# A change to a kernel

A Trainium2 kernel in raw Bass. Each change is traced through the code before it is run; then its result is given, and at the end why.

## The inputs

From the reference program:

~~~python
D_MODEL = 1024
BATCH = 1
SEQ = 2048
DEPTH = 1
CHUNK = 64
Q_BLOCK = 128
D_MIX = D_MODEL
GDN_HEADS = 4
GDN_HEAD_DIM = 128
GDN_WIDTH = GDN_HEADS * GDN_HEAD_DIM
FOX_HEADS = 8
FOX_HEAD_DIM = (D_MIX - GDN_WIDTH) // FOX_HEADS
FOX_WIDTH = FOX_HEADS * FOX_HEAD_DIM
CONV_K = 4
DEEP_ALPHA = (2.0 * DEPTH) ** 0.25
DEEP_BETA = (8.0 * DEPTH) ** -0.25
LN_EPS = 1e-5
NORM_EPS = 1e-6
IN_SIZES = (3 * GDN_WIDTH, GDN_WIDTH, GDN_HEADS, GDN_HEADS,
            FOX_WIDTH, FOX_WIDTH, FOX_WIDTH, FOX_WIDTH, FOX_HEADS)
IN_COLS = sum(IN_SIZES)
kernel_name = "hymba_gdn_fox_deepnorm_layer"
_drawn_inputs = setup_inputs
def setup_inputs(seed: int = 0) -> dict:
    key = jax.random.key(seed)
    ks = jax.random.split(key, 11)
    x = jax.random.normal(ks[0], (BATCH, SEQ, D_MODEL), jnp.float32)
    col_scale = np.concatenate([
        np.ones(2 * GDN_WIDTH), np.full(GDN_WIDTH, DEEP_BETA),
        np.ones(GDN_WIDTH + 2 * GDN_HEADS),
        np.ones(2 * FOX_WIDTH), np.full(FOX_WIDTH, DEEP_BETA),
        np.ones(FOX_WIDTH + FOX_HEADS)]).astype(np.float32)
    w_in = (jax.random.normal(ks[1], (DEPTH, D_MODEL, IN_COLS), jnp.float32)
            * (D_MODEL ** -0.5) * jnp.asarray(col_scale))
    conv_w = jax.random.normal(ks[2], (DEPTH, CONV_K, 3 * GDN_WIDTH), jnp.float32) * (CONV_K ** -0.5)
    a_log = jnp.log(jax.random.uniform(ks[3], (DEPTH, GDN_HEADS), jnp.float32, 1.0, 16.0))
    dt = jnp.exp(jax.random.uniform(ks[4], (DEPTH, GDN_HEADS), jnp.float32,
                                    float(np.log(1e-3)), float(np.log(1e-1))))
    dt_bias = dt + jnp.log(-jnp.expm1(-dt))
    gdn_norm_w = 1.0 + 0.1 * jax.random.normal(ks[5], (DEPTH, GDN_HEAD_DIM), jnp.float32)
    fox_f_bias = jax.random.uniform(ks[6], (DEPTH, FOX_HEADS), jnp.float32, 1.0, 4.0)
    w_out = (jax.random.normal(ks[7], (DEPTH, D_MIX, D_MODEL), jnp.float32)
             * (D_MIX ** -0.5) * DEEP_BETA)
    ln_g = 1.0 + 0.1 * jax.random.normal(ks[8], (DEPTH, D_MODEL), jnp.float32)
    ln_b = 0.1 * jax.random.normal(ks[9], (DEPTH, D_MODEL), jnp.float32)
    return {"x": x, "w_in": w_in, "conv_w": conv_w, "a_log": a_log, "dt_bias": dt_bias,
            "gdn_norm_w": gdn_norm_w, "fox_f_bias": fox_f_bias, "w_out": w_out,
            "ln_g": ln_g, "ln_b": ln_b}
def setup_inputs(seed=0):
    import zlib
    import numpy as np
    out = dict(_drawn_inputs(seed))
    spreads = {}
    factors = {'fox_f_bias': 127.24}
    for name, (base, spread) in spreads.items():
        noise = np.random.default_rng([zlib.crc32(name.encode()), seed]).standard_normal(out[name].shape)
        drawn = base * np.exp(spread * noise) if base else spread * noise
        out[name] = __import__('jax').numpy.asarray(drawn.astype(out[name].dtype))
    for name, factor in factors.items():
        out[name] = (out[name] * factor).astype(out[name].dtype)
    return out
~~~

## The kernel

This version passes the check below. Parts that the changes do not touch are left out, as marked.

~~~python
from contextlib import ExitStack
import numpy as np
import concourse.bass as bass
from concourse import mybir
F32 = mybir.dt.float32
F32R = mybir.dt.float32r
BF16 = mybir.dt.bfloat16
ALU = mybir.AluOpType
ACT = mybir.ActivationFunctionType
AX = mybir.AxisListType
P = 128
SEQ = 2048
D_MODEL = 1024
KT = D_MODEL // P
# ... lines 15 to 17 left out
GH, GD = 4, 128
FH, FD = 8, 64
CONV_K = 4
DEEP_ALPHA = 2.0 ** 0.25
# ... lines 22 to 37 left out
BLOCK = 512
PER = BLOCK // CHUNK
HALF = CHUNK // 2
ARENA = 11276
LATE = 8
XS = 4
ORDER = ([("gate", 0), ("za", 0), ("za", 1)] + [(kind, h) for h in range(GH) for kind in ("v", "k", "q")]
# ... lines 45 to 48 left out
W_OF = {"gate": lambda j: 0, "q": lambda j: 1 + j, "k": lambda j: 5 + j, "v": lambda j: 9 + j, "za": lambda j: 13 + j,
# ... lines 50 to 91 left out
def project(nc, io, scr):
    with ExitStack() as ctx:
        def sb(name, shape, dt=F32):
            return ctx.enter_context(nc.sbuf_tensor(name, shape, dt))
        taken = []
        def sem(name):
            taken.append(nc.alloc_semaphore(name=name))
            return taken[-1]
        def sems(name, n):
            return [sem(f"{name}{i}") for i in range(n)]
# ... lines 102 to 108 left out
        x_hi = sb("x_hi", [P, KT, SEQ], F32R)
        x_lo = sb("x_lo", [P, KT, SEQ], F32R)
        w_raw = sb("w_raw", [P, KT * P])
# ... lines 112 to 137 left out
        early = carve(A, [(f"xs{i}", SEQ) for i in range(XS)])
        xs = [early[f"xs{i}"] for i in range(XS)]
        gate = carve(A, [("y", SEQ), ("mag", SEQ), ("log", SEQ), ("mask", SEQ), ("neg", SEQ), ("sel", P)])
        pre = carve(A, [("u0", 516), ("u1", 516), ("u2", 516), ("res0", BLOCK), ("res1", BLOCK),
                        ("res2", BLOCK), ("sq", BLOCK), ("kn", BLOCK), ("vb", BLOCK), ("kend", BLOCK), ("kT", SEQ),
                        ("DT0", BLOCK), ("DT1", BLOCK), ("DT2", BLOCK), ("DTb", BLOCK),
                        ("grow0", BLOCK), ("grow1", BLOCK), ("brow0", BLOCK), ("brow1", BLOCK)])
# ... lines 145 to 149 left out
        res = [pre[f"res{i}"] for i in range(3)]
# ... lines 151 to 156 left out
        kT = pre["kT"].rearrange("p (b i t) -> p b i t", b=4, t=P)
        N3 = inv["N"].rearrange("p (s c) -> p s c", c=HALF)
        X3 = inv["X"].rearrange("p (c d) -> p c d", d=HALF)
        banks = [ctx.enter_context(nc.psum_tensor(f"bank{i}", [P, BLOCK], F32)) for i in range(8)]
        def four(i):
            return banks[i][:].rearrange("p (i t) -> p i t", t=P)
# ... lines 163 to 168 stand in the diff
             "gate_consts_landed", "gate_consts_set", "pads_set", "sel_zeroed"))
        bank_free = sems("bank_free", 8)
        ring_ready, ring_stored = sems("ring_ready", RING), sems("ring_stored", RING)
        z_tanh = sem("z_tanh")
        (gate_y, gate_mag, gate_exp, gate_ln, gate_log, gate_scaled, gate_mult_ready, scan_mask_set, gate_cum, neg_ready,
         beta_ready, gates_stored, cols_in_psum, cols_ready, gcol_ready, last_in_psum, kdec_arg, decays_ready) = (sem(n) for n in (
# ... lines 175 to 177 left out
        u_ready, tap_ready, conv_step, conv_ready, tanh_ready, res_ready = (
            sem(n) for n in ("u_ready", "tap_ready", "conv_step", "conv_ready", "tanh_ready", "res_ready"))
        (tv_done, vb_ready, sqk_ready, ssk_done, tk_done, kk_ready, rk_ready, kn_ready, tn_done, kT_ready, kend_ready,
         gap_ready, DT_ready, DTb_ready, sqq_ready, ssq_done, gq_done, qe_ready, LT_ready,
         intra_ready) = (sem(n) for n in (
# ... lines 183 to 185 left out
        grow_landed, brow_landed = sems("grow_landed", 2), sems("brow_landed", 2)
        stored = {n: sems(f"stored_{n}", 2) for n in ("vb", "kend", "LT")}
        q_stored = sems("stored_q", 3)
        intra_stored, cols_stored = sems("stored_intra", 3), sem("cols_stored")
        kT_stored = sems("stored_kT", 4)
        inv_landed, X_set, inv_mul, inv_add, XT_turned, inv_stored = (
            sem(n) for n in ("inv_landed", "X_set", "inv_mul", "inv_add", "XT_turned", "inv_stored"))
        feat_of = {"za": ZA_T, "zb": ZB_T, "fv": VB_T}
        RING_OF = {"vb": 0, "kend": 1, "LT": 2}
        def before_overwrite(eng, name, m):
            if m == 0:
                eng.wait_ge(ring_stored[RING_OF[name]], 32)
            if m >= 2:
                eng.wait_ge(stored[name][m % 2], 16 * (m // 2))
        def ring_free(eng, r):
# ... lines 201 to 204 left out
            for name, i in RING_OF.items():
                if r == 2 * RING + i:
                    eng.wait_ge(stored[name][0], 16 * 8)
        def ring_home(s, e):
            kind, j, b = what_of(s)
            cut = slice(b * BLOCK, (b + 1) * BLOCK)
            if kind in feat_of:
                return scr["feat"][feat_of[kind] + j][:, cut]
            return scr[{"fq": "q_", "fk": "k_"}[kind] + ("hi", "lo")[e]][j][:, cut]
        with nc.Block() as block:
# ... lines 215 to 233 stand in the diff
                sp.dma_start(gate_mult[DECAY:DECAY + GH, :], io["a_log"]).then_inc(gate_consts_landed, 16)
                for k in range(4, KT):
                    load_x(k)
                load_w(2)
                sp.dma_start(taps[:], io["taps"]).then_inc(taps_landed, 16)
                sp.dma_start(ident[:], io["ident"]).then_inc(consts_landed, 16)
                sp.dma_start(late[:], io["masks"][:, LATE, :]).then_inc(consts_landed, 16)
                def load_grow(m):
                    h, b = BLOCKS_M[m]
                    cut = slice(b * BLOCK, (b + 1) * BLOCK)
                    if m >= 2:
                        sp.wait_ge(gap_ready, 4 * (m - 1))
                    sp.dma_start(pre[f"grow{m % 2}"], scr["gates"][DECAY + h:DECAY + h + 1, cut].broadcast_to([P, BLOCK]))\
                      .then_inc(grow_landed[m % 2], 16)
                def load_brow(m):
                    h, b = BLOCKS_M[m]
                    cut = slice(b * BLOCK, (b + 1) * BLOCK)
                    if m >= 2:
                        sp.wait_ge(DTb_ready, m - 1)
                    sp.dma_start(pre[f"brow{m % 2}"], scr["gates"][BETA + h:BETA + h + 1, cut].broadcast_to([P, BLOCK]))\
# ... lines 254 to 258 left out
                for s in range(1, END):
                    if s % 4 == 3 and s > 4 and s // 4 + 2 < N_TILES:
                        load_w(s // 4 + 2)
# ... lines 262 to 293 left out
                    if s == INV_FIRST - 2:
                        for i in range(2):
                            for n in ("vb", "kend", "LT"):
                                sp.wait_ge(stored[n][i], 16 * 8)
# ... lines 298 to 303 left out
                        for hf in range(2):
                            cut = slice(hf * HALF, (hf + 1) * HALF)
                            for h in range(GH):
                                at = hf * HALF + h * NCH
                                sp.dma_start(N3[at:at + NCH], scr["g_LT"][:, cut, h, cut]).then_inc(inv_landed, 16)
                    if s == N_SLOTS - 8:
                        sp.wait_ge(XT_turned, 1)
                        for hf in range(2):
                            cut = slice(hf * HALF, (hf + 1) * HALF)
                            for h in range(GH):
                                at = hf * HALF + h * NCH
                                sp.dma_start(scr["g_XT"][:, cut, h, :], N3[at:at + NCH]).then_inc(inv_stored, 16)
# ... lines 316 to 324 left out
            def _(pe):
                def prepass(s, q):
                    for m, (h, b) in enumerate(BLOCKS_M):
                        sv, sk, sq_at = (SLOT_OF[kind, h, b] for kind in CONVS)
                        if q == 1 and s == sv + 2:
                            pe.wait_ge(res_ready, CONV_N[sv] + 1)
# ... lines 331 to 336 left out
                        if q == 1 and s == sk + 2:
# ... lines 338 to 344 left out
                            pe.wait_ge(res_ready, CONV_N[sk] + 1)
# ... lines 346 to 360 left out
                        if q == 0 and s == sq_at + 2:
                            pe.wait_ge(res_ready, CONV_N[sq_at] + 1)
# ... lines 363 to 368 left out
                            for i in range(PER):
                                q_i = res[CONV_N[sq_at] % 3][:, i * P:(i + 1) * P]
# ... lines 371 to 373 left out
                        if q == 1 and s == sq_at + 2:
# ... lines 375 to 378 left out
                            for i in range(PER):
                                mm = pe.matmul(banks[B_SS][:, PER + i:PER + i + 1], sq[:, i, :], ones[:], start=True, stop=True)
                            mm.then_inc(ssq_done, 1)
                def gate_columns(s, q):
                    if s == GATE_T_SLOT and q == 2:
                        pe.wait_ge(beta_ready, 1)
                        pe.wait_ge(consts_landed, 32)
                        for bk in range(4):
                            pe.wait_ge(bank_free[3 + bk], 1)
                            for i in range(4):
                                c = 4 * bk + i
                                mm = pe.transpose(banks[3 + bk][:, i * P:i * P + GATES], logs[0:GATES, c * P:(c + 1) * P],
                                                  ident[0:GATES, 0:GATES])
                            mm.then_inc(cols_in_psum, 1)
                    if s == GATE_T_SLOT + 2 and q == 2:
                        pe.wait_ge(gcol_ready, 2)
# ... lines 395 to 411 stand in the diff
                        if s < N_SLOTS:
                            if b == 0 and k % 4 == 0:
                                pe.wait_ge(w_split, 2 * i + k // 4 + 1)
                            if k == 0:
                                pe.wait_ge(bank_free[bank_of(s)], bank_uses(s))
                            for n, (w, x) in enumerate(((w_hi, x_hi), (w_hi, x_lo), (w_lo, x_hi))):
                                mm = pe.matmul(banks[bank_of(s)][:], w[:, i % 2, k * P:(k + 1) * P],
                                               x[:, k, b * BLOCK:(b + 1) * BLOCK],
                                               start=(k == 0 and n == 0), stop=(k == KT - 1 and n == 2))
                            if k == KT - 1:
                                mm.then_inc(projected, 1)
# ... lines 423 to 426 left out
            def _(pool):
# ... lines 428 to 435 left out
                def split(t):
                    par = t % 2
                    for part in range(2):
                        cut = slice(part * KT * P // 2, (part + 1) * KT * P // 2)
                        pool.wait_ge(w_hi_ready, 2 * t + part + 1)
                        pool.tensor_tensor(w_lo[:, par, cut], w_raw[:, cut], w_hi[:, par, cut].bitcast(F32), ALU.subtract)\
                            .then_inc(w_split, 1)
                split(0)
                split(1)
                pool.wait_ge(x_split, KT)
# ... lines 446 to 449 left out
                for s in range(1, END):
# ... lines 451 to 458 left out
                    for m, (h, b) in enumerate(BLOCKS_M):
# ... lines 460 to 465 left out
                        if s == sq_at + 2:
# ... lines 467 to 469 left out
                            pool.tensor_tensor(DTb[m % 2], DT[m % 3], brow[m % 2], ALU.mult).then_inc(DTb_ready, 1)
                    if s == INV_FIRST - 2:
                        for i in range(2):
                            for n in ("vb", "kend", "LT"):
                                pool.wait_ge(stored[n][i], 16 * 8)
# ... lines 475 to 479 left out
                        pool.wait_ge(ssq_done, 16)
                        pool.memset(inv["X"], 0.0).then_inc(X_set, 1)
                        pool.wait_ge(X_set, 1)
                        pool.memset(inv["X"][:, 0::HALF + 1], 1.0).then_inc(X_set, 1)
            @block.scalar
# ... lines 485 to 498 stand in the diff
                   .then_inc(gate_mult_ready, 1)
                high_part(2)
                act.wait_ge(gate_y, 4)
                act.activation(mag[0:GATES, :], y[0:GATES, :], ACT.Abs).then_inc(gate_mag, 1)
                act.wait_ge(gate_mag, 1)
# ... lines 504 to 511 left out
                def evac(s):
                    kind, j, b = what_of(s)
                    bank = banks[bank_of(s)]
                    r = RING_AT[s]
                    if kind != "gate":
                        act.wait_ge(projected, s + 1)
                    if kind in CONVS:
# ... lines 519 to 530 left out
                        act.wait_ge(res_ready, n)
                        act.activation(acc, bank[:], ACT.Copy, scale=taps[:, TAP_OF[kind] + j, 3:4]).then_inc(tap_ready, 1)
                        if b < 3:
                            if n > 0:
                                act.wait_ge(conv_ready, max(n - 2, 0) if b == 1 else n)
                            act.activation(u[1 + b % 2][:, 1:4], bank[:, BLOCK - 3:], ACT.Copy).then_inc(bank_free[bank_of(s)], 1)
                        else:
                            act.wait_ge(tap_ready, n + 1)
                            act.sem_inc(bank_free[bank_of(s)], 1)
# ... lines 540 to 546 left out
                    elif kind == "fv":
# ... lines 548 to 550 left out
                        act.sem_inc(bank_free[bank_of(s)], 1)
                for s in range(1, END):
# ... lines 553 to 561 left out
                    if s == GATE_T_SLOT + 3:
                        act.wait_ge(last_in_psum, 1)
                        act.activation(flat(elast), banks[6][:, 0:NCH * GH], ACT.Exp).then_inc(decays_ready, 1)
                        act.wait_ge(kdec_arg, 1)
                        act.activation(kdec[:], kdec[:], ACT.Exp).then_inc(decays_ready, 1)
                    for m, (h, b) in enumerate(BLOCKS_M):
                        sk, sq_at = SLOT_OF["k", h, b], SLOT_OF["q", h, b]
                        if s == sk + 2:
                            act.wait_ge(res_ready, CONV_N[sk] + 1)
# ... lines 571 to 574 left out
                            act.activation(flat(sq), res[CONV_N[sk] % 3], ACT.Square).then_inc(sqk_ready, 1)
                        if s == sk + 4:
# ... lines 577 to 580 left out
                            act.activation(flat(kT[:, b]), banks[B_TN][:], ACT.Copy).then_inc(kT_ready, 1)
                        if s == sq_at + 2:
                            act.wait_ge(res_ready, CONV_N[sq_at] + 1)
# ... lines 584 to 586 left out
                            act.activation(flat(sq), res[CONV_N[sq_at] % 3], ACT.Square).then_inc(sqq_ready, 1)
                    if is_conv(s - 1):
                        n = CONV_N[s - 1]
                        act.wait_ge(conv_ready, n + 1)
                        if n >= 3:
# ... lines 592 to 597 left out
                            else:
                                act.wait_ge(gq_done, m + 1)
                                act.wait_ge(q_stored[n % 3], 16 * sum(ORDER[t // 4][0] == "q" and CONV_N[t] % 3 == n % 3
                                                                      for t in CONV_SLOTS[:n]))
                        act.activation(res[n % 3], acc, ACT.Tanh, scale=0.5).then_inc(tanh_ready, 1)
# ... lines 603 to 618 left out
                            before_overwrite(act, "kend", m)
                            for i in range(PER):
                                act.activation(kend[m % 2][:, i, :], kn[:, i, :], ACT.Copy,
                                               scale=kdec[:, PER * b + i, h:h + 1]).then_inc(kend_ready, 1)
                    if s == INV_LAST + 1:
                        act.wait_ge(inv_add, INV_STEPS)
# ... lines 625 to 632 stand in the diff
                dve.wait_ge(x_split, KT)
                dve.memset(mask[0:GATES, :], 1.0).then_inc(scan_mask_set, 1)
                dve.wait_ge(scan_mask_set, 1)
                dve.memset(mask[DECAY:DECAY + GH, :].rearrange("p (c t) -> p c t", t=CHUNK)[:, :, 0:1], 0.0)\
                   .then_inc(scan_mask_set, 1)
                dve.wait_ge(gate_consts_set, 2)
                dve.wait_ge(gate_consts_landed, 48)
                for b in range(4):
                    dve.wait_ge(projected, b + 1)
                    dve.tensor_scalar(y[0:GATES, b * BLOCK:(b + 1) * BLOCK], banks[b][0:GATES, :], gate_bias[:], gate_sign[:],
                                      ALU.add, ALU.mult).then_inc(gate_y, 1)
                    dve.wait_ge(gate_y, b + 1)
                    dve.sem_inc(bank_free[b], 1)
                def gate_logs():
                    dve.wait_ge(gate_ln, 1)
                    dve.scalar_tensor_tensor(mag[0:GATES, :], y[0:GATES, :], 0.0, logs[0:GATES, :], ALU.min, ALU.subtract)\
                       .then_inc(gate_log, 1)
                def gate_scales():
                    dve.wait_ge(gate_log, 1)
                    dve.wait_ge(gate_mult_ready, 1)
                    dve.tensor_scalar(y[0:GATES, :], mag[0:GATES, :], gate_mult[:], None, ALU.mult).then_inc(gate_scaled, 1)
                def gate_scan():
                    dve.wait_ge(gate_scaled, 1)
                    dve.wait_ge(scan_mask_set, 2)
                    dve.tensor_tensor_scan(logs[0:GATES, :], mask[0:GATES, :], y[0:GATES, :], 0.0, ALU.mult, ALU.add)\
                       .then_inc(gate_cum, 1)
                def gate_columns():
                    dve.wait_ge(consts_landed, 32)
                    for bk in range(4):
                        dve.wait_ge(cols_in_psum, bk + 1)
                        src = banks[3 + bk][:].rearrange("p (c r) -> p c r", c=4)
                        cut = slice(4 * bk, 4 * bk + 4)
# ... lines 665 to 667 left out
                        dve.tensor_copy(gcol[:, cut, GH:], src[:, :, DECAY:DECAY + GH]).then_inc(cols_ready, 1)
                def gate_products():
                    dve.wait_ge(gcol_ready, 1)
                    dve.tensor_tensor(bexp, gexp, qe, ALU.mult).then_inc(gcol_ready, 1)
                def gate_decays():
                    dve.wait_ge(last_in_psum, 1)
                    dve.wait_ge(decays_ready, 1)
                    dve.tensor_tensor(kdec[:], banks[6][:, 0:NCH * GH].rearrange("p (c h) -> p c h", h=GH), gcol[:, :, GH:],
                                      ALU.subtract).then_inc(kdec_arg, 1)
                def z_product(s):
# ... lines 678 to 683 left out
                    dve.sem_inc(bank_free[bank_of(s)], 1)
                def low_part(s):
# ... lines 686 to 693 left out
                    dve.sem_inc(bank_free[bank_of(s)], 1)
# ... lines 695 to 710 left out
                def conv_end(s):
# ... lines 712 to 714 left out
                    dve.scalar_tensor_tensor(res[n % 3], res[n % 3], 1.0, acc, ALU.add, ALU.mult).then_inc(res_ready, 1)
                def before_conv(s):
                    for m, (h, b) in enumerate(BLOCKS_M):
                        sv, sk, sq_at = (SLOT_OF[kind, h, b] for kind in CONVS)
                        cut = slice(PER * b, PER * (b + 1))
                        if s == sv + 3:
                            dve.wait_ge(tv_done, m + 1)
                            before_overwrite(dve, "vb", m)
                            dve.tensor_tensor(vb[m % 2], four(B_VG), wide(gcol[:, cut, h], P), ALU.mult).then_inc(vb_ready, 1)
# ... lines 724 to 730 left out
                        if s == sq_at + 3:
                            dve.wait_ge(ssq_done, m + 1)
                            dve.tensor_scalar(qe[:, cut, h], banks[B_SS][:, PER:2 * PER], GD * NORM_EPS, 4 * GD * NORM_EPS ** 2,
                                              ALU.mult, ALU.add).then_inc(qe_ready, 1)
                def after_conv(s):
                    for m, (h, b) in enumerate(BLOCKS_M):
                        if s == SLOT_OF["k", h, b] + 2:
# ... lines 738 to 740 left out
                            dve.tensor_scalar(kk[:], banks[B_SS][:, 0:PER], 4 * NORM_EPS, None, ALU.add).then_inc(kk_ready, 1)
                        if s == SLOT_OF["q", h, b] + 2:
                            dve.wait_ge(gq_done, m + 1)
                            dve.wait_ge(DTb_ready, m + 1)
                            dve.scalar_tensor_tensor(DTb[m % 2], four(B_VG), -1.0, DTb[m % 2], ALU.mult, ALU.mult).then_inc(LT_ready, 1)
                            dve.tensor_tensor(DT[m % 3], four(B_KC), DT[m % 3], ALU.mult).then_inc(intra_ready, 1)
                def inverse(j):
                    rows, cols = INV_STEPS - j, j + 1
                    step = inv["tmp"][:, 0:rows * cols].rearrange("p (c d) -> p c d", d=cols)
# ... lines 750 to 754 left out
                    dve.tensor_tensor(step, N3[:, j, j + 1:].unsqueeze(2).broadcast_to([P, rows, cols]),
                                      X3[:, j:j + 1, 0:cols].broadcast_to([P, rows, cols]), ALU.mult).then_inc(inv_mul, 1)
                    dve.wait_ge(inv_mul, j + 1)
                    below = X3[:, j + 1:, 0:cols]
                    dve.tensor_tensor(below, below, step, ALU.add).then_inc(inv_add, 1)
# ... lines 760 to 802 left out
def first_unit(G):
    return UNITS.index((G // NB, G % NB, 0))
def last_unit(G):
    return first_unit(G) + 4 * (G % NB) + 3
def aux_items():
    at = {}
    def put(s, item):
        at.setdefault(max(s, -1), []).append(item)
    def slot_of(n):
        if n < 4:
            return -1
        if n < 12:
            return (n - 4) // 3
        if n < 24:
            return 3 + (n - 12) // 2
        return 9 + (n - 24) * 10 // 16 if n < 40 else n - LEAD
    for i in range(4):
        for b in range(4):
            put(2 * PER_HEAD * i - 36 + 5 * b if i else (-1, 2, 8, 18)[b], ("v", i, b))
    n = 0
    for G in range(N_GROUPS):
        g = G % NB
        for a in range(4):
# ... lines 826 to 832 stand in the diff
AUX_AT = aux_items()
AUX_AT[-1].sort(key=lambda item: ("max", "row", "v").index(item[0]))
AUX = [x for s in sorted(AUX_AT) for x in AUX_AT[s]]
AUX_INDEX = {x: n for n, x in enumerate(AUX)}
ROW_SLOT = {item[1]: s for s in AUX_AT for item in AUX_AT[s] if item[0] == "row"}
def unit(s):
# ... lines 839 to 841 left out
    return h, g, kb, off, d >= 0, slice(0 if d == 3 else P, 2 * P)
def mix(nc, io, scr):
    with ExitStack() as ctx:
        def sb(name, shape, dt=F32):
            return ctx.enter_context(nc.sbuf_tensor("m_" + name, shape, dt))
        def bank(name):
            return ctx.enter_context(nc.psum_tensor("m_" + name, [P, 512], F32))
        def sem(name):
            return ctx.enter_context(nc.semaphore("m_" + name))
        def sems(name, n):
            return [sem(f"{name}{i}") for i in range(n)]
# ... lines 853 to 890 left out
        S, R2, vn, o, osq, on = (sb(n, [P, GH, P]) for n in ("S", "R2", "vn", "o", "osq", "on"))
# ... lines 892 to 897 left out
        (consts_landed, forget_landed, cols_in_psum, fcol_ready, max_rows_set, q_rows_set, ones_set, consts_split,
         K_rows_set, ident_landed) = (sem(n) for n in (
             "consts_landed", "forget_landed", "cols_in_psum", "fcol_ready", "max_rows_set", "q_rows_set", "ones_set",
             "consts_split", "K_rows_set", "ident_landed"))
        K1_landed, K2_landed, Q_landed = sems("K1_landed", 2), sems("K2_landed", 2), sems("Q_landed", 4)
        QM_landed, zb_landed, yb_stored = sems("QM_landed", 2), sems("zb_landed", 2), sems("yb_stored", 2)
        (v_landed, aux_ready, aux_used, v_hi_ready, v_ready, mcol_ready, max_diag_ready, row_ready,
         scores_ready, p_ready, p_hi_ready, p_lo_ready, pv_done, den_ready, rcol_ready, rec_diag_ready, gated_ready,
         yb_ready) = (sem(n) for n in (
# ... lines 907 to 909 left out
        keep_landed, norm_landed, half_w_ready, S_zeroed, XT_zeroed, causal_ready = (sem(n) for n in (
            "keep_landed", "norm_landed", "half_w_ready", "S_zeroed", "XT_zeroed", "causal_ready"))
        chunk_landed, za_landed, ya_stored = sems("chunk_landed", 2), sems("za_landed", 2), sems("ya_stored", 2)
        (e1_done, T1_ready, e2_done, XT_ready, ks_done, R2_ready, vn_done, vn_ready, intra_masked, qs_done, qs_ready, o_done,
         o_ready, d_done, S_ready, osq_ready, so_sum, so_ready, ro_ready, on_ready, ty_done, ya_ready) = (sem(n) for n in (
# ... lines 915 to 925 left out
        with nc.Block() as block:
            @block.sync
            def _(sp):
# ... lines 929 to 934 left out
                def cut(G):
# ... lines 936 to 1014 left out
            def _(pe):
# ... lines 1016 to 1053 left out
                def scores(s):
                    h, g, kb, off, diagonal, cut = unit(s)
# ... lines 1056 to 1151 left out
            def _(act):
# ... lines 1153 to 1155 left out
                def chain(item, n):
# ... lines 1157 to 1165 left out
                    elif item == "QS":
# ... lines 1167 to 1170 left out
                        for h in range(GH):
                            last = act.activation(o[:, h, :], rb4[:, h, :], ACT.Copy, scale=gexp[:, n, h:h + 1])
# ... lines 1173 to 1246 left out
            def _(dve):
# ... lines 1248 to 1258 left out
                def do_aux(item):
# ... lines 1260 to 1264 left out
                    if kind == "v":
                        i, blk = what
                        cut = slice(blk * 4, blk * 4 + 4)
# ... lines 1268 to 1304 left out
                    else:
# ... lines 1306 to 1312 left out
                        dve.sem_inc(aux_used, 1)
                def finish(h, g):
# ... lines 1315 to 1321 left out
                    dve.tensor_tensor(gated[G % 2][:], pv[G % 2][0:FD, :], zb[G % 2][:], ALU.mult).then_inc(gated_ready, 1)
                def chain(item, n):
                    t = R[n % 2]
                    if item == "KS":
                        if n == 0:
                            dve.wait_ge(keep_landed, 16)
                            dve.wait_ge(norm_landed, 16)
                            dve.tensor_scalar(half_w[:], norm_w[:], 0.5, None, ALU.mult).then_inc(half_w_ready, 1)
                        dve.wait_ge(ks_done, n + 1)
                        for h in range(GH):
                            last = dve.scalar_tensor_tensor(R2[:, h, :], rb4[:, h, :], bexp[:, n, h:h + 1], t["vb"][:, h, :],
                                                            ALU.mult, ALU.add)
                        last.then_inc(R2_ready, 1)
                    elif item == "O":
                        dve.wait_ge(o_done, n + 1)
                        dve.tensor_tensor(o[:], rb4, o[:], ALU.add).then_inc(o_ready, 1)
                    elif item == "D":
                        dve.wait_ge(d_done, n + 1)
                        for h in range(GH):
                            last = dve.scalar_tensor_tensor(S[:, h, :], S[:, h, :], elast[:, n, h:h + 1], rb4[:, h, :],
                                                            ALU.mult, ALU.add)
                        last.then_inc(S_ready, 1)
                    elif item == "TY":
# ... lines 1345 to 1347 left out
                        dve.scalar_tensor_tensor(t["za"][:], rb4, half_w[:], t["za"][:], ALU.mult, ALU.mult).then_inc(ya_ready, 1)
                def sums(n):
# ... lines 1350 to 1353 left out
                    dve.scalar_tensor_tensor(so[:], so[:], 1.0 / GD, qe[:, n, :], ALU.mult, ALU.add).then_inc(so_ready, 1)
                def normed(n):
                    dve.wait_ge(ro_ready, n + 1)
                    done(dve, ty_done, n - 1)
                    dve.tensor_tensor(on[:], o[:], wide(ro[:], P), ALU.mult).then_inc(on_ready, 1)
                for item in AUX_AT[-1]:
                    if item[0] == "row":
                        dve.wait_ge(cols_in_psum, 1)
                        dve.tensor_scalar(fcol[:].rearrange("p h c -> p c h"), st[0][:, 0:NCH * FH].rearrange("p (c h) -> p c h", h=FH),
                                          -1.0, None, ALU.mult).then_inc(fcol_ready, 1)
                    do_aux(item)
                for s in range(END_SLOT + 1):
# ... lines 1366 to 1371 left out
                    for at, step in ((3, sums), (5, normed)):
                        item, n = CHUNK_AT.get(s - at, (None, 0))
                        if item == "O":
                            step(n)
def project_out(nc, io, scr, out):
    TILES = SEQ // P
    WIDE = 4
    with ExitStack() as ctx:
        def sb(name, shape, dt=F32):
            return ctx.enter_context(nc.sbuf_tensor("o_" + name, shape, dt))
        def sem(name):
            return ctx.enter_context(nc.semaphore("o_" + name))
        def sems(name, n):
            return [sem(f"{name}{i}") for i in range(n)]
        w_raw = [sb(f"w_raw{i}", [P, D_MODEL]) for i in range(KT)]
        w_hi = sb("w_hi", [P, KT, D_MODEL], F32R)
        w_lo = sb("w_lo", [P, KT, D_MODEL], F32R)
        ln_g, ln_b = sb("ln_g", [P, D_MODEL]), sb("ln_b", [P, D_MODEL])
        y = [sb(f"y{i}", [P, KT, P]) for i in range(2)]
        y_hi = [sb(f"y_hi{i}", [P, KT, P], F32R) for i in range(WIDE)]
        y_lo = [sb(f"y_lo{i}", [P, KT, P], F32R) for i in range(WIDE)]
        x = [sb(f"x{i}", [P, D_MODEL]) for i in range(2)]
        h = [sb(f"h{i}", [P, D_MODEL]) for i in range(2)]
        scaled = [sb(f"scaled{i}", [P, D_MODEL]) for i in range(2)]
        res = [sb(f"res{i}", [P, D_MODEL]) for i in range(2)]
        stats = sb("stats", [P, 2, 6])
        mv = sb("mv", [P, 2])
        rstd0, rstd = sb("rstd0", [P, 1]), sb("rstd", [P, 1])
        half = sb("half", [P, 1])
# ... lines 1401 to 1409 stand in the diff
        with nc.Block() as block:
            @block.sync
            def _(sp):
                def load_y(t):
                    if t >= 2:
                        sp.wait_ge(y_lo_ready, t - 1)
                    sp.dma_start(y[t % 2][:], mixed[t]).then_inc(y_landed[t % 2], 16)
                def load_x(t):
                    if t >= 2:
                        sp.wait_ge(h_ready, t - 1)
# ... lines 1420 to 1426 stand in the diff
                load_y(2)
                sp.dma_start(w_raw[3][:], io["w_out"][3]).then_inc(w_landed[3], 16)
                load_y(3)
                for k in (5, 7):
                    sp.dma_start(w_raw[k][:], io["w_out"][k]).then_inc(w_landed[k], 16)
                load_x(0)
                load_x(1)
                for t in range(4, TILES):
                    load_y(t)
                    load_x(t - 2)
                    if t >= 5:
                        store(t - 5)
                for t in range(TILES - 5, TILES):
                    if TILES > t + 3 >= TILES - 2:
# ... lines 1441 to 1466 stand in the diff
                    if k == KT - 1:
                        mm.then_inc(summed, 1)
                for k in range(KT):
                    pe.wait_ge(w_split, k + 1)
                    for t in range(WIDE):
                        if k == 0:
                            pe.wait_ge(y_lo_ready, t + 1)
                        step(t, k)
# ... lines 1475 to 1482 stand in the diff
                    act.dma_start(w_raw[k][:], io["w_out"][k]).then_inc(w_landed[k], 16)
                act.dma_start(ln_g[:], io["ln_g"].broadcast_to([P, D_MODEL])).then_inc(ln_landed, 16)
                act.dma_start(ln_b[:], io["ln_b"].broadcast_to([P, D_MODEL])).then_inc(ln_landed, 16)
                def high_y(t):
                    act.wait_ge(y_landed[t % 2], 16 * (t // 2 + 1))
                    if t >= WIDE:
                        act.wait_ge(summed, t - WIDE + 1)
                        act.wait_ge(y_lo_ready, t - WIDE + 1)
                    act.activation(y_hi[t % WIDE][:], y[t % 2][:], ACT.Copy).then_inc(y_hi_ready, 1)
                def high_w(k):
                    act.wait_ge(w_landed[k], 16)
                    act.activation(w_hi[:, k, :], w_raw[k][:], ACT.Copy).then_inc(w_hi_ready, 1)
                high_y(0)
                high_w(0)
                high_y(1)
                high_w(1)
                high_y(2)
                high_y(3)
                for k in range(2, KT):
# ... lines 1502 to 1507 stand in the diff
                    dve.wait_ge(y_hi_ready, t + 1)
                    if t >= WIDE:
                        dve.wait_ge(summed, t - WIDE + 1)
                    dve.tensor_tensor(y_lo[t % WIDE][:], y[t % 2][:], y_hi[t % WIDE][:].bitcast(F32), ALU.subtract)\
                       .then_inc(y_lo_ready, 1)
                def low_w(k):
                    dve.wait_ge(w_hi_ready, k + 1)
                    dve.tensor_tensor(w_lo[:, k, :], w_raw[k][:], w_hi[:, k, :].bitcast(F32), ALU.subtract)\
                       .then_inc(w_split, 1)
                low_y(0)
                low_w(0)
                low_y(1)
                low_w(1)
                low_y(2)
                low_y(3)
                for k in range(2, KT):
# ... lines 1524 to 1565 stand in the diff
    scr = {
        "feat": scratch("feat", (N_FEAT, P, SEQ)),
        "gates": scratch("gates", (GATES, SEQ)),
        "neg_cum": scratch("neg_cum", (FH, SEQ)),
        "mixT": scratch("mixT", (KT, P, SEQ)),
    }
    for n in ("q_hi", "q_lo", "k_hi", "k_lo"):
        scr[n] = scratch(n, (4, P, SEQ))
    project(nc, io, scr)
    mix(nc, io, scr)
    project_out(nc, io, scr, out)
def tiles_of(w, columns):
    return w[:, columns].reshape(KT, P, P).transpose(1, 0, 2).reshape(P, KT * P)
# ... lines 1579 to 1585 left out
def kernel(x, w_in, conv_w, a_log, dt_bias, gdn_norm_w, fox_f_bias, w_out, ln_g, ln_b):
# ... lines 1587 to 1592 left out
    gates = np.zeros((D_MODEL, P), w.dtype)
# ... lines 1594 to 1617 left out
    io = {n: nc.dram_tensor("in_" + n, a.shape, F32, kind="ExternalInput").ap() for n, a in arrays.items()}
# ... lines 1619 to 1622 left out
~~~

## The check

Each version is built for the chip and then run in the instruction-level simulator with its race detector on. The run must end, and the outputs must be finite and agree with the reference within bounds. A version can fail by a data race, a semaphore race, a deadlock, NaN or inf, wrong values, a read of memory that it has not written, or a refusal by the build. The simulator fills memory that was never written with NaN and refuses most reads of bytes that still belong to an earlier tile.

## Change 1, to the kernel above

~~~diff
--- before.py
+++ after.py
@@ -163,6 +163,7 @@
         acc = banks[7][:]
         B_VG, B_KC, B_SS, B_TN = 3, 4, 5, 6
         x_landed, w_landed = sems("x_landed", XS), sem("w_landed")
+        x0_split, x0_hi_ready, x0_landed, w0_landed = sem("x0_split"), sem("x0_hi_ready"), sems("x0_landed", 4), sems("w0_landed", 2)
         (x_hi_ready, x_split, w_hi_ready, w_split, projected, taps_landed, consts_landed, gate_consts_landed,
          gate_consts_set, pads_set, sel_zeroed) = (sem(n) for n in (
              "x_hi_ready", "x_split", "w_hi_ready", "w_split", "projected", "taps_landed", "consts_landed",
@@ -215,19 +216,21 @@
             @block.sync
             def _(sp):
                 def load_w(t):
-                    if t > 0:
-                        sp.wait_ge(w_split, 2 * t)
+                    sp.wait_ge(w_split, 2 * t)
                     sp.dma_start(w_raw[:], io["w"][W_OF[ORDER[t][0]](ORDER[t][1])]).then_inc(w_landed, 16)
                 def load_x(k):
                     if k >= XS:
                         sp.wait_ge(x_split, k - XS + 1)
                     sp.dma_start(xs[k % XS], io["xT"][k]).then_inc(x_landed[k % XS], 16)
-                load_w(0)
-                load_x(0)
-                load_x(1)
-                load_w(1)
-                load_x(2)
-                load_x(3)
+                first_w = io["w"][W_OF[ORDER[0][0]](ORDER[0][1])]
+                middle = KT * P // 2
+                sp.dma_start(w_raw[:, 0:middle], first_w[:, 0:middle]).then_inc(w0_landed[0], 16)
+                for b in range(4):
+                    cut = slice(b * BLOCK, (b + 1) * BLOCK)
+                    sp.dma_start(xs[0][:, cut], io["xT"][0][:, cut]).then_inc(x0_landed[b], 16)
+                sp.dma_start(w_raw[:, middle:], first_w[:, middle:]).then_inc(w0_landed[1], 16)
+                for k in range(1, XS):
+                    load_x(k)
                 sp.wait_ge(gate_consts_set, 2)
                 sp.dma_start(gate_bias[DECAY:DECAY + GH, :], io["dt_bias"]).then_inc(gate_consts_landed, 16)
                 sp.dma_start(gate_bias[FORGET:FORGET + FH, :], io["f_bias"]).then_inc(gate_consts_landed, 16)
@@ -395,17 +398,19 @@
                         pe.wait_ge(sel_zeroed, 2)
                         pe.matmul(banks[6][:, 0:NCH * GH].rearrange("p (c h) -> p c h", h=GH), sel,
                                   gcol[:, :, GH:], start=True, stop=True).then_inc(last_in_psum, 1)
-                for k in range(KT):
-                    pe.wait_ge(x_split, k + 1)
-                    for t in range(2):
-                        if k % 4 == 0:
-                            pe.wait_ge(w_split, 2 * t + k // 4 + 1)
+                for k, t in [(0, 0), (1, 0), (0, 1), (1, 1)] + [(k, t) for k in range(2, KT) for t in range(2)]:
+                    if k > 0:
+                        pe.wait_ge(x_split, k + 1)
+                    if k % 4 == 0:
+                        pe.wait_ge(w_split, 2 * t + k // 4 + 1)
+                    for b in range(4):
+                        if k == 0 and t == 0:
+                            pe.wait_ge(x0_split, b + 1)
                         for n, (w, x) in enumerate(((w_hi, x_hi), (w_hi, x_lo), (w_lo, x_hi))):
-                            for b in range(4):
-                                mm = pe.matmul(banks[4 * t + b][:], w[:, t, k * P:(k + 1) * P], x[:, k, b * BLOCK:(b + 1) * BLOCK],
-                                               start=(k == 0 and n == 0), stop=(k == KT - 1 and n == 2))
-                                if k == KT - 1 and n == 2:
-                                    mm.then_inc(projected, 1)
+                            mm = pe.matmul(banks[4 * t + b][:], w[:, t, k * P:(k + 1) * P], x[:, k, b * BLOCK:(b + 1) * BLOCK],
+                                           start=(k == 0 and n == 0), stop=(k == KT - 1 and n == 2))
+                        if k == KT - 1:
+                            mm.then_inc(projected, 1)
                 for s in range(FIRST, END):
                     i, b = divmod(s, 4)
                     for k in range(KT):
@@ -485,14 +490,16 @@
             def _(act):
                 def high_part(t):
                     par = t % 2
-                    act.wait_ge(w_landed, 16 * (t + 1))
                     if t >= 2:
                         act.wait_ge(projected, 4 * (t - 1))
                         act.wait_ge(w_split, 2 * (t - 1))
                     for part in range(2):
+                        act.wait_ge(*((w_landed, 16 * t) if t else (w0_landed[part], 16)))
                         cut = slice(part * KT * P // 2, (part + 1) * KT * P // 2)
                         act.activation(w_hi[:, par, cut], w_raw[:, cut], ACT.Copy).then_inc(w_hi_ready, 1)
                 high_part(0)
+                act.wait_ge(w_split, 2)
+                act.dma_start(w_raw[:], io["w"][W_OF[ORDER[1][0]](ORDER[1][1])]).then_inc(w_landed, 16)
                 high_part(1)
                 act.wait_ge(gate_consts_landed, 48)
                 act.activation(gate_mult[DECAY:DECAY + GH, :], gate_mult[DECAY:DECAY + GH, :], ACT.Exp)\
@@ -625,8 +632,17 @@
                         act.activation(N3, X3.rearrange("p c d -> p d c"), ACT.Copy).then_inc(XT_turned, 1)
             @block.vector
             def _(dve):
-                for k in range(KT):
-                    dve.wait_ge(x_landed[k % XS], 16 * (k // XS + 1))
+                for b in range(4):
+                    cut = slice(b * BLOCK, (b + 1) * BLOCK)
+                    dve.wait_ge(x0_landed[b], 16)
+                    dve.tensor_copy(x_hi[:, 0, cut], xs[0][:, cut]).then_inc(x0_hi_ready, 1)
+                    dve.wait_ge(x0_hi_ready, b + 1)
+                    dve.tensor_tensor(x_lo[:, 0, cut], xs[0][:, cut], x_hi[:, 0, cut].bitcast(F32), ALU.subtract).then_inc(x0_split, 1)
+                dve.wait_ge(x0_split, 4)
+                dve.sem_inc(x_hi_ready, 1)
+                dve.sem_inc(x_split, 1)
+                for k in range(1, KT):
+                    dve.wait_ge(x_landed[k % XS], 16 * (k // XS + 1 if k % XS else 1))
                     dve.tensor_copy(x_hi[:, k, :], xs[k % XS]).then_inc(x_hi_ready, 1)
                     dve.wait_ge(x_hi_ready, k + 1)
                     dve.tensor_tensor(x_lo[:, k, :], xs[k % XS], x_hi[:, k, :].bitcast(F32), ALU.subtract).then_inc(x_split, 1)
@@ -826,7 +842,7 @@
             for kb4 in range(g + 1):
                 put(slot_of(n), ("max", G, a, kb4))
                 n += 1
-        put(slot_of(n - 1) + 1 if G else -1, ("row", G))
+        put(min(slot_of(n - 1) + 2, first_unit(G) - 1) if G else -1, ("row", G))
         put(last_unit(G) + LAG + SUM_AFTER, ("sum", G))
         put(last_unit(G) + LAG + SCALE_AFTER, ("scale", G))
     return at
@@ -1401,9 +1417,9 @@
         banks = [ctx.enter_context(nc.psum_tensor(f"o_bank{i}", [P, D_MODEL], F32)) for i in range(WIDE)]
         w_landed, y_landed, x_landed, stored = sems("w_landed", KT), sems("y_landed", 2), sems("x_landed", 2), sems("stored", 2)
         (w_hi_ready, w_split, ln_landed, half_set, y_hi_ready, y_lo_ready, summed, h_ready, stats_ready, mv_ready, var_ready,
-         rstd_ready, normed, scaled_ready, res_ready) = (sem(n) for n in (
+         rstd_ready, centered, res_ready) = (sem(n) for n in (
              "w_hi_ready", "w_split", "ln_landed", "half_set", "y_hi_ready", "y_lo_ready", "summed", "h_ready", "stats_ready",
-             "mv_ready", "var_ready", "rstd_ready", "normed", "scaled_ready", "res_ready"))
+             "mv_ready", "var_ready", "rstd_ready", "centered", "res_ready"))
         mixed = scr["mixT"].rearrange("k p (n t) -> n p k t", t=P)
         x_rows = io["x"].rearrange("(n t) d -> n t d", t=P)
         out_rows = out.rearrange("(n t) d -> n t d", t=P)
@@ -1420,7 +1436,8 @@
                     sp.dma_start(x[t % 2][:], x_rows[t]).then_inc(x_landed[t % 2], 16)
                 def store(t):
                     sp.wait_ge(res_ready, t + 1)
-                    sp.dma_start(out_rows[t], res[t % 2][:]).then_inc(stored[t % 2], 16)
+                    cut = slice(0, 512 if t == TILES - 1 else D_MODEL)
+                    sp.dma_start(out_rows[t][:, cut], res[t % 2][:, cut]).then_inc(stored[t % 2], 16)
                 load_y(0)
                 load_y(1)
                 sp.dma_start(w_raw[1][:], io["w_out"][1]).then_inc(w_landed[1], 16)
@@ -1441,26 +1458,21 @@
                         load_x(t + 3)
                     store(t)
                 for i in range(2):
-                    sp.wait_ge(stored[i], 16 * TILES // 2)
+                    sp.wait_ge(stored[i], 16 * (TILES // 2 + i))
             @block.gpsimd
             def _(pool):
                 pool.memset(half[:], -0.5).then_inc(half_set, 1)
                 pool.wait_ge(half_set, 1)
-                pool.wait_ge(ln_landed, 32)
                 for t in range(TILES):
                     pool.wait_ge(var_ready, t + 1)
                     if t > 0:
-                        pool.wait_ge(normed, t)
+                        pool.wait_ge(res_ready, t)
                     pool.tensor_tensor(rstd[:], rstd0[:], half[:], ALU.pow).then_inc(rstd_ready, 1)
-                    pool.wait_ge(normed, t + 1)
-                    if t >= 2:
-                        pool.wait_ge(res_ready, t - 1)
-                    pool.tensor_tensor(scaled[t % 2][:], h[t % 2][:], ln_g[:], ALU.mult).then_inc(scaled_ready, 1)
             @block.tensor
             def _(pe):
-                def step(t, k):
+                def step(t, k, columns=(0, 1)):
                     for n, (a, b) in enumerate(((y_hi, w_hi), (y_hi, w_lo), (y_lo, w_hi))):
-                        for c in range(D_MODEL // 512):
+                        for c in columns:
                             cut = slice(c * 512, (c + 1) * 512)
                             mm = pe.matmul(banks[t % WIDE][:, cut], a[t % WIDE][:, k, :], b[:, k, cut],
                                            start=(k == 0 and n == 0), stop=(k == KT - 1 and n == 2))
@@ -1475,8 +1487,9 @@
                 for t in range(WIDE, TILES):
                     pe.wait_ge(y_lo_ready, t + 1)
                     pe.wait_ge(h_ready, t - WIDE + 1)
-                    for k in range(KT):
-                        step(t, k)
+                    for columns in ((0,), (1,)) if t == TILES - 1 else ((0, 1),):
+                        for k in range(KT):
+                            step(t, k, columns)
             @block.scalar
             def _(act):
                 for k in (0, 2, 4, 6):
@@ -1502,6 +1515,8 @@
                     high_w(k)
                 for t in range(WIDE, TILES):
                     high_y(t)
+                act.wait_ge(res_ready, TILES + 1)
+                act.dma_start(out_rows[TILES - 1][:, 512:], res[(TILES - 1) % 2][:, 512:]).then_inc(stored[(TILES - 1) % 2], 16)
             @block.vector
             def _(dve):
                 def low_y(t):
@@ -1524,42 +1539,50 @@
                     low_w(k)
                 def norm(t):
                     dve.wait_ge(x_landed[t % 2], 16 * (t // 2 + 1))
-                    dve.wait_ge(summed, t + 1)
                     if t >= 2:
-                        dve.wait_ge(scaled_ready, t - 1)
-                    dve.scalar_tensor_tensor(h[t % 2][:], x[t % 2][:], DEEP_ALPHA, banks[t % WIDE][:], ALU.mult, ALU.add)\
-                       .then_inc(h_ready, 1)
-                    dve.wait_ge(h_ready, t + 1)
-                    if t > 0:
-                        dve.wait_ge(mv_ready, t)
-                    dve.bn_stats(stats[:, 0, :], h[t % 2][:, 0:512])
-                    dve.bn_stats(stats[:, 1, :], h[t % 2][:, 512:]).then_inc(stats_ready, 1)
+                        dve.wait_ge(centered, t - 1)
+                    parts = 2 if t == TILES - 1 else 1
+                    for i in range(parts):
+                        cut = slice(i * 512, (i + 1) * 512) if parts == 2 else slice(0, D_MODEL)
+                        dve.wait_ge(summed, t + 1 + i)
+                        dve.scalar_tensor_tensor(h[t % 2][:, cut], x[t % 2][:, cut], DEEP_ALPHA, banks[t % WIDE][:, cut],
+                                                 ALU.mult, ALU.add).then_inc(h_ready, 1)
+                        dve.wait_ge(h_ready, t + 1 + i)
+                        if t > 0:
+                            dve.wait_ge(mv_ready, t)
+                        for c in range(2 * i // parts, 2 * (i + 1) // parts):
+                            last = dve.bn_stats(stats[:, c, :], h[t % 2][:, c * 512:(c + 1) * 512])
+                    last.then_inc(stats_ready, 1)
                     dve.wait_ge(stats_ready, t + 1)
                     if t > 0:
-                        dve.wait_ge(normed, t)
+                        dve.wait_ge(centered, t)
                     dve.bn_aggr(mv[:], stats[:]).then_inc(mv_ready, 1)
                     dve.wait_ge(mv_ready, t + 1)
                     if t > 0:
                         dve.wait_ge(rstd_ready, t)
                     dve.tensor_scalar(rstd0[:], mv[:, 1:2], LN_EPS, None, ALU.add).then_inc(var_ready, 1)
+                def center(t):
+                    if t >= 2:
+                        dve.wait_ge(res_ready, t - 1)
+                    dve.scalar_tensor_tensor(scaled[t % 2][:], h[t % 2][:], mv[:, 0:1], ln_g[:], ALU.subtract, ALU.mult)\
+                       .then_inc(centered, 1)
                 def finish(t):
+                    dve.wait_ge(centered, t + 1)
                     dve.wait_ge(rstd_ready, t + 1)
-                    dve.tensor_scalar(h[t % 2][:], h[t % 2][:], mv[:, 0:1], rstd[:], ALU.subtract, ALU.mult)\
-                       .then_inc(normed, 1)
-                def shifted(t):
-                    dve.wait_ge(scaled_ready, t + 1)
                     if t >= 2:
                         dve.wait_ge(stored[t % 2], 16 * (t // 2))
-                    dve.tensor_tensor(res[t % 2][:], scaled[t % 2][:], ln_b[:], ALU.add).then_inc(res_ready, 1)
+                    parts = 2 if t == TILES - 1 else 1
+                    for i in range(parts):
+                        cut = slice(i * 512, (i + 1) * 512) if parts == 2 else slice(0, D_MODEL)
+                        dve.scalar_tensor_tensor(res[t % 2][:, cut], scaled[t % 2][:, cut], rstd[:], ln_b[:, cut], ALU.mult, ALU.add)\
+                           .then_inc(res_ready, 1)
                 dve.wait_ge(ln_landed, 32)
                 for t in range(TILES):
                     norm(t)
+                    center(t)
                     if t + WIDE < TILES:
                         low_y(t + WIDE)
                     finish(t)
-                    if t > 0:
-                        shifted(t - 1)
-                shifted(TILES - 1)
 def build(nc, io, out):
     def scratch(name, shape, dt=F32):
         return nc.dram_tensor("dram_" + name, shape, dt).ap()
~~~

### Trace

1. The hunks, in order.
 - Project semaphores: adds x0_split, x0_hi_ready, x0_landed[4], w0_landed[2].
 - SP: weight tile 0 arrives in halves, x tile 0 in four 512-column pieces; load_w(1) leaves SP.
 - PE: new (k,t) order, with b outside n, over banks 0 to 7.
 - ACT: high_part waits per half and issues weight tile 1 itself.
 - DVE: x tile 0 is split in four, then sem_inc on x_hi_ready and x_split.
 - mix: the slot of the "row" item moves.
 - project_out: normed, scaled_ready and shifted are replaced by centered; Pool keeps only the pow; the last tile is computed and stored in halves.

2. x tile 0. For b=0..3, DVE waits x0_landed[b]>=16, writes x_hi[:,0,cut], waits x0_hi_ready>=b+1, then writes x_lo and increments x0_split. PE at (0,0) waits x0_split>=b+1 before reading that cut. At (0,1) no x wait runs, but PE has already passed x0_split>=4. Each piece has its own DMA semaphore, so the partial-count hazard of shared in-flight semaphores, which the Trainium skill describes for DMA, does not arise.

3. Could x_hi_ready or x_split be miscounted? After x0_split>=4, each receives 1 by sem_inc. k=1 then waits x_hi_ready>=2, which needs both the sem_inc and the copy. k=7 ends with x_split=8=KT, as the Pool and DVE waits want. load_x(4) waits x_split>=1, which comes after every read of xs[0].

4. The landed expression parses as (k//XS+1) if k%XS else 1. k=1,2,3 give 16 on slots 1 to 3. k=4 gives 16 on slot 0, its first DMA under x_landed[0]. k=5..7 give 32. All counts fit.

5. Weights. high_part(0) waits w0_landed[0], then w0_landed[1], at 16 each. Pool's split(0) waits w_hi_ready 1 and 2, so its w_raw reads follow the landings. Does ACT's DMA overwrite w_raw too early? It waits w_split>=2, meaning Pool has read both halves, and w_hi_ready 2 precedes that. high_part(1) waits w_landed>=16. SP's load_w(2) waits w_split>=4, so its increment follows that wait; high_part(2) waits 32. The two issuing queues never have w_landed increments in flight together.

6. PE order (0,0),(1,0),(0,1),(1,1),(2,0)... Tile 0 waits w_split 1 at k=0 and 2 at k=4; tile 1 waits 3 and 4. (1,0) wants x_split 2, and load_x(1) on SP has no wait before it. w_split 3 needs ACT's DMA, which needs only w_split 2. No cycle. Each bank has one group: start at k=0,n=0 and stop at k=7,n=2. `projected` gets 1..4 at (7,0) and 5..8 at (7,1), each on the n=2 matmul of its bank, so DVE's projected>=b+1 names bank b.

7. Operands: `first_w[:, 0:middle]` covers 512 of 1024 columns, matching w_raw. The four x cuts tile 2048. The eight new semaphores go through sem(), hence into `taken`; the visible count in project is under the 256 on the core, of which some are reserved.

8. mix row slot. Assuming UNITS runs in order (as last_unit suggests), first units are 0, 4, 12, 24, 40 and so on. G=1: the last max has n=11, slot 2; row at min(4,3)=3, unchanged. G=2: n=23, slot 8; row at min(10,11)=10, formerly 9. G=3: n=39, slot 18; row at min(20,23)=20, formerly 19. G=7: n=79, slot 79-LEAD; row at min(81-LEAD,63). The row stays at or after its last max if LEAD>=16. The old placement 80-LEAD being no later than slot 64 needs the same bound. LEAD itself is left out.

9. Does another item now fall between? max(3,...) n=24 and n=25 are both in slot 9, so they now precede row 2 in slot 10. If these maxima shared a buffer that row 2 still reads, the row would be wrong. The bodies of "max" and "row" in do_aux are left out, so the indexing by G is not visible. AUX and AUX_INDEX derive from the same table, as does ROW_SLOT, so engines following them stay consistent. This remains an open risk, not a finding.

10. project_out, norm(t). h[t%2] is rewritten after centered>=t-1, meaning center(t-2) is done. bn_aggr waits centered>=t before replacing mv, whose last reader is center(t-1). rstd0 waits rstd_ready>=t. Pool writes rstd after res_ready>=t, meaning finish(t-1) has read it. center(t) writes scaled[t%2] after res_ready>=t-1, covering finish(t-2). finish(t) waits centered>=t+1 and rstd_ready>=t+1. The algebra is ((h-mean)*ln_g)*rstd+ln_b, the same function. ln_landed>=32 still stands on DVE, the only engine that now reads ln_g and ln_b.

11. Last tile, t=15. PE runs columns (0,) for k=0..7, giving summed 16, then (1,), giving 17. DVE waits 16 and 17. Does reading half 0 collide with PE? banks[3] is [P,1024] fp32, 4096 bytes, so the halves are separate 2 KiB banks, and the Trainium skill's PSUM page counts collisions per bank and quadrant. h_ready becomes 16, 17, matching t+1+i. bn_stats runs c=0 then c=1 and stats_ready rises once to 16. In the other tiles range(0,2) matches the old pair.

12. Stores. finish(15) gives res_ready 16 and 17. SP stores columns 0:512 at 16; ACT stores 512: at 17. DVE's second write is disjoint from SP's read. stored[0] ends at 8*16=128 and stored[1] at 7*16+16+16=144=16*(8+1). finish(15) wanted 112, met only by tiles 1..13. The two closing DMAs share stored[1], yet the only wait over them demands the full total.

13. Is there a cycle now that finish(t) precedes norm(t+1)? SP at iteration t does load_x(t-2), needing h_ready t-3, that is norm(t-4), hence finish(t-5), which wants tile t-7 stored. SP has issued stores up to t-6. At the tail, load_x(15) needs norm(13), hence finish(12), hence tile 10, which is stored. low_y(t+4) needs load_y(t+4), preceded by store(t-2), whose finish has already run. It drains.

14. Weighing: all printed counts close. The riskiest new access is the overlap of DVE's half-0 read of banks[3] with PE's half-1 writes, closed by `dve.wait_ge(summed, t + 1 + i)` and the bank split. The row placement depends on hidden lines, and is the main reserve. The forecast is that the version passes.

Verdict before the run: it passes the check (chance of passing: 82 in 100).

### Result

The version passed the check. It also gave the right result on a Trainium2 chip.

## Why change 1 passed

A near version failed with a semaphore race:

~~~text
SemaphoreRace: Activation (I-5111) waits for semaphore $104 w_landed >= 16, which can be met by SP (I-52) (incremented it to 16) and also by SP (I-57) (incremented it to 32): on hardware the wait may pass after either.
~~~

From that version to this one:

~~~diff
--- before.py
+++ after.py
@@ -164,5 +164,5 @@
         B_VG, B_KC, B_SS, B_TN = 3, 4, 5, 6
         x_landed, w_landed = sems("x_landed", XS), sem("w_landed")
-        x0_split, x0_hi_ready = sem("x0_split"), sem("x0_hi_ready")
+        x0_split, x0_hi_ready, x0_landed, w0_landed = sem("x0_split"), sem("x0_hi_ready"), sems("x0_landed", 4), sems("w0_landed", 2)
         (x_hi_ready, x_split, w_hi_ready, w_split, projected, taps_landed, consts_landed, gate_consts_landed,
          gate_consts_set, pads_set, sel_zeroed) = (sem(n) for n in (
@@ -225,9 +225,9 @@
                 first_w = io["w"][W_OF[ORDER[0][0]](ORDER[0][1])]
                 middle = KT * P // 2
-                sp.dma_start(w_raw[:, 0:middle], first_w[:, 0:middle]).then_inc(w_landed, 16)
+                sp.dma_start(w_raw[:, 0:middle], first_w[:, 0:middle]).then_inc(w0_landed[0], 16)
                 for b in range(4):
                     cut = slice(b * BLOCK, (b + 1) * BLOCK)
-                    sp.dma_start(xs[0][:, cut], io["xT"][0][:, cut]).then_inc(x_landed[0], 16)
-                sp.dma_start(w_raw[:, middle:], first_w[:, middle:]).then_inc(w_landed, 16)
+                    sp.dma_start(xs[0][:, cut], io["xT"][0][:, cut]).then_inc(x0_landed[b], 16)
+                sp.dma_start(w_raw[:, middle:], first_w[:, middle:]).then_inc(w0_landed[1], 16)
                 for k in range(1, XS):
                     load_x(k)
@@ -495,5 +495,5 @@
                         act.wait_ge(w_split, 2 * (t - 1))
                     for part in range(2):
-                        act.wait_ge(w_landed, 16 * (t + 2 if t else part + 1))
+                        act.wait_ge(*((w_landed, 16 * t) if t else (w0_landed[part], 16)))
                         cut = slice(part * KT * P // 2, (part + 1) * KT * P // 2)
                         act.activation(w_hi[:, par, cut], w_raw[:, cut], ACT.Copy).then_inc(w_hi_ready, 1)
@@ -635,5 +635,5 @@
                 for b in range(4):
                     cut = slice(b * BLOCK, (b + 1) * BLOCK)
-                    dve.wait_ge(x_landed[0], 16 * (b + 1))
+                    dve.wait_ge(x0_landed[b], 16)
                     dve.tensor_copy(x_hi[:, 0, cut], xs[0][:, cut]).then_inc(x0_hi_ready, 1)
                     dve.wait_ge(x0_hi_ready, b + 1)
@@ -643,5 +643,5 @@
                 dve.sem_inc(x_split, 1)
                 for k in range(1, KT):
-                    dve.wait_ge(x_landed[k % XS], 16 * (k // XS + 1 + (3 if k == XS else 0)))
+                    dve.wait_ge(x_landed[k % XS], 16 * (k // XS + 1 if k % XS else 1))
                     dve.tensor_copy(x_hi[:, k, :], xs[k % XS]).then_inc(x_hi_ready, 1)
                     dve.wait_ge(x_hi_ready, k + 1)
~~~

The place most easily broken is the startup loads, where several DMAs are in flight at once. SP issues the first weight half, four pieces of x tile 0 and the second half with no wait between them.

ACT must know that the first half is in before it copies it to `w_hi`. In the near version both halves incremented `w_landed`, and ACT waited for `w_landed` >= 16. The message says that wait can be met by SP I-52 (to 16) or I-57 (to 32). These are the two half loads: in the near version they are the first two DMAs on `w_landed`, and the second half is the sixth of six DMAs that SP issues in a row, which fits I-52 to I-57.

The rule comes from the message, and the Trainium skill's DMA page gives the cause. Up to 16 engines increment separately, so a later DMA's early increments can fill the count while the first has bytes missing.

Here `w0_landed[0]` and `w0_landed[1]` each have one DMA and a full wait of 16. `x0_landed[b]` does the same for the four x pieces, which shared `x_landed[0]` in the near version.

`w_landed` now starts with tile 1, issued by ACT after `act.wait_ge(w_split, 2)`. `load_w(2)` waits for `w_split` >= 4, which needs both of `high_part(1)`'s copies and so follows their waits for 16.

The trace in hindsight. Steps 2 and 5 decided it: one semaphore per in-flight piece, and `w_landed` increments kept apart. Step 1 is false in "Pool keeps only the pow": Pool also keeps `pool.memset(half[:], -0.5)`. The recounts agree: `x_split` ends at 8, `w_landed` waits are 16 then 32, `stored[1]` ends at 144, `summed` reaches 17. Steps 8 and 9 rested on left-out lines, among them LEAD, UNITS and the bodies for "max" and "row". The pass and the right result on the chip settle that row placement for this build and these inputs. Step 14 named the half-tile read of `banks[3]` as the riskiest access, whereas the near version shows the shared landing semaphore was the place that broke.

To carry over. When one load is cut into pieces that are in flight together and consumed one by one, check that each piece has its own semaphore, and that every later wait on the old semaphore is recounted.
